# A change to a kernel

A Trainium2 kernel in Tile. Each change is traced through the code before it is run; then its result is given, and at the end why.

## The inputs

From the reference program:

~~~python
D_MODEL = 1024
BATCH = 1
SEQ = 512
DEPTH = 1
GRID_W = 64
CTX_LEN = 256
HG_HEADS = 4
HG_HEAD_DIM = 128
HG_WIDTH = HG_HEADS * HG_HEAD_DIM
DN_HEADS = 4
DN_HEAD_DIM = 128
DN_WIDTH = DN_HEADS * DN_HEAD_DIM
MIX_WIDTH = HG_WIDTH + DN_WIDTH
HG_CHUNK = 32
DN_CHUNK = 64
CONV_SIZE = 3
N_GROUPS = 4
EXPERTS_PER_GROUP = 4
N_EXPERTS = N_GROUPS * EXPERTS_PER_GROUP
TOP_K_IN_GROUP = 2
EXPERT_FF = 512
NORM_EPS = 1e-6
IN_SPLITS = [HG_WIDTH] * 5 + [DN_WIDTH] * 4 + [DN_HEADS] * 4
IN_COLS = sum(IN_SPLITS)
DEPTH_2 = 2
HEAD_DIM = 64
ROPE_THETA = 10000.0
Q_BLOCK = 128
EPS = 1e-6
N_MOD = 6
DIFF_HEADS = 4
DIFF_QK_DIM = HEAD_DIM
DIFF_V_DIM = 2 * HEAD_DIM
GQA_Q_HEADS = 8
GQA_KV_HEADS = 2
GQA_GROUP = GQA_Q_HEADS // GQA_KV_HEADS
ATTN_IN = DIFF_HEADS * (4 * DIFF_QK_DIM + DIFF_V_DIM) + (GQA_Q_HEADS + 2 * GQA_KV_HEADS) * HEAD_DIM
ATTN_OUT = DIFF_HEADS * DIFF_V_DIM + GQA_Q_HEADS * HEAD_DIM
SGU_DIM = D_MODEL
SGU_GROUPS = 4
SGU_CHUNK = 128
FFN_DIM = 2816
CONV_W = 3
def setup_inputs(seed=0):
    out = dict(first_inputs(seed))
    for name, value in second_inputs(seed + 1).items():
        if name != "x":
            out[name + "_2"] = value
    return out
def setup_inputs(seed=0):
    import zlib
    import numpy as np
    out = dict(_drawn_inputs(seed))
    spreads = {}
    factors = {'ctx': 3.984,
     'c_ctx': 6.634,
     'norm1_w': 7.722,
     'norm2_w': 6.238,
     'hg_norm_w': 8.0,
     'dn_norm_w': 8.0,
     'b_group': 8.0,
     'b_expert': 29.238,
     'final_norm_w': 2.741,
     'diff_lq1_2': 22.328,
     'diff_lq2_2': 3.477,
     'diff_lk2_2': 2.988,
     'diff_subln_2': 13.068,
     'gqa_q_norm_2': 8.0,
     'gqa_k_norm_2': 8.0,
     'sgu_b_s_2': 7.483,
     'ffn_conv_b_2': 19.026,
     'ffn_norm_2': 3.804,
     'diff_lk1_2': 8.0,
     'sgu_v_norm_2': 6.918}
    for name, (base, spread) in spreads.items():
        noise = np.random.default_rng([zlib.crc32(name.encode()), seed]).standard_normal(out[name].shape)
        drawn = base * np.exp(spread * noise) if base else spread * noise
        out[name] = jnp.asarray(drawn.astype(out[name].dtype))
    for name, factor in factors.items():
        out[name] = (out[name] * factor).astype(out[name].dtype)
    return out
~~~

## The kernel

This version passes the check below. Parts that the changes do not touch are left out, as marked.

~~~python
import math
from contextlib import ExitStack, contextmanager
from itertools import chain
import numpy as np
import concourse.bass as bass
import concourse.tile as tile
from concourse.bass import ds
from concourse import mybir
F32 = mybir.dt.float32
F32R = mybir.dt.float32r
BF16 = mybir.dt.bfloat16
I32 = mybir.dt.int32
# ... lines 13 to 18 left out
P = 128
D = 1024
KD = 8
T = 512
TC = 256
EPS = 1e-6
FFN = 2816
def const_arrays():
# ... lines 27 to 40 left out
    names, cols, off = {}, [], 0
    for k, v in cst.items():
        v = v.reshape(P, -1)
        names[k] = (off, v.shape[1])
        cols.append(v)
        off += v.shape[1]
    return names, np.ascontiguousarray(np.concatenate(cols, axis=1), dtype=np.float32)
# ... lines 48 to 90 left out
def feature_major(a):
    return np.asarray(a)[0].T.reshape(KD, P, -1).transpose(1, 0, 2)
def router_layout(inputs):
    w = np.zeros((P, KD, 32), np.float32)
    for n, o in (("w_group", 0), ("w_expert", 4)):
        a = np.asarray(inputs[n])[0].reshape(KD, P, -1).transpose(1, 0, 2)
        w[:, :, o:o + a.shape[2]] = a
    b = np.concatenate([np.asarray(inputs[n]).reshape(1, -1) for n in ("b_group", "b_expert")], axis=1)
    return w.reshape(P, -1), b
def in_turn(parts, most, every, fill=None, newest=False):
    parts, active, turn, more = iter(parts), [], 0, True
    while active or more:
        if more and len(active) < most and turn % every == 0 or not active:
            part = next(parts, None)
# ... lines 105 to 108 left out
        for part in list(active[::-1] if newest else active):
            if next(part, active) is active:
                active.remove(part)
        next(fill or iter(()), None)
    for _ in fill or ():
        pass
def side_by_side(*parts):
    parts = list(parts)
    while parts:
        parts = [p for p in parts if next(p, p) is not p]
        yield
def half_speed(steps):
    for _ in steps:
        yield
        yield
# ... lines 124 to 129 stand in the diff
    for f0 in (0, 11):
        for f in range(f0, f0 + 10, 2):
            up += [((f * P, 256),), ((FFN + f * P, 256),)]
        f = f0 + 10
# ... lines 134 to 141 stand in the diff
UNITS, UNIT_AT = weight_units(), {}
for _n, _us in UNITS.items():
    _o = 0
    for _k0, _nk, _cs in _us:
        UNIT_AT[_n, _k0, _nk, _cs] = _o
        _o += P * _nk * sum(c[1] for c in _cs)
def unit_layout(name, a):
    a = np.asarray(a)
    a = a.reshape(-1, *a.shape[-2:])
    out = []
    for k0, nk, cs in UNITS[name]:
        u = np.concatenate([a[:, k0 * P:(k0 + nk) * P, c:c + n] for c, n in cs], axis=2)
        out.append(u.reshape(len(a), nk, P, -1).transpose(0, 2, 1, 3).reshape(len(a), -1))
    return np.concatenate(out, axis=1)
class Weights:
# ... lines 157 to 160 left out
    def at(self, k0, nk, cols):
        o = UNIT_AT[self.name, self.k + k0, nk, tuple(cols)]
        s = slice(o, o + P * nk * sum(c[1] for c in cols))
# ... lines 164 to 168 left out
class Kern:
# ... lines 170 to 172 left out
        self.cp = pool("cp", 1)
        self.wp = pool("wp", 2)
        self.sp = pool("sp", 2)
        self.ps = pool("ps", 3, space=PSUM)
# ... lines 177 to 182 left out
    def phase(self, mm=0, split=4, raw=None):
        outer = self.scope, self.rawx
        with ExitStack() as self.scope:
            if mm:
                self.mmp = self.pool("mm", mm, space=PSUM)
# ... lines 188 to 195 left out
    def reload(self, t, spilled):
        for k in range(0, KD, 2):
            self.nc.sync.dma_start(t.bitcast(F32)[:, k:k + 2, :], spilled[:, k:k + 2, :])
        return t
    def pool(self, name, bufs=1, **k):
        return self.scope.enter_context(self.tc.tile_pool(name=name, bufs=bufs, side=self.side, **k))
    def split(self, hi, lo, src, hi_eng=None, lo_eng=None):
        nc = self.nc
        if hi_eng is None:
            nc.scalar.copy(hi, src)
# ... lines 206 to 208 left out
    def consts(self):
        nc = self.nc
        cst = self.cp.tile([P, CST.shape[1]], F32, name="cst")
        self.ident = cst[:, 0:P]
        for cols in (slice(0, P), slice(P, CST.shape[1])):
            nc.sync.dma_start(cst[:, cols], self.aps["cst"][:, cols])
            if cols.start == 0:
# ... lines 216 to 225 left out
    def router(self):
        nc = self.nc
        self.wr = self.cp.tile([P, KD, 32], F32, name="wr")
# ... lines 229 to 231 left out
    def rsqrt(self, dst, src, scale=1.0, eps=EPS):
        nc = self.nc
        nc.vector.tensor_scalar(dst, src, scale, eps, op0=ALU.mult, op1=ALU.add)
        nc.gpsimd.tensor_tensor(dst, dst, self.mhalf[:, :dst.shape[-1]], op=ALU.pow)
    def exp_ln(self):
        self.tc.keep_in_program_order(self.nc.scalar.preload_act_table_set("natural_log_exp_and_others"))
    def vectors(self):
        self.vflat = self.cp.tile([P, VEC_COLS], F32, name="vec")
        for cols in (slice(0, 32), slice(32, VEC_COLS)):
            self.nc.sync.dma_start(self.vflat[:, cols], self.aps["vec"][:, cols])
# ... lines 242 to 246 left out
    def silu_cols(self, name, name2):
        nc = self.nc
        cc = self.cp.tile([P, KD, 32], F32, name="cc_" + name)
        nc.vector.memset(cc, 0.0)
        for j, nme in enumerate((name, name2)):
# ... lines 252 to 254 left out
    def matvec_steps(self, cc, w, bias, out, chunks, pool=None, bufs=2, mm=False):
        nc = self.nc
        todo = iter([(ch, half) for ch in chunks for half in range(2)])
        def load():
            ch, half = next(todo, (0, None))
# ... lines 260 to 266 left out
        for ch in chunks:
            bank = lambda shape: self.mmp.tile(shape, F32, name="mm") if mm else \
# ... lines 269 to 276 left out
            ev = self.sp.tile([P, T], F32, name="sq", tag=f"sq{T}", bufs=3)
# ... lines 278 to 323 left out
        if ts.start in (None, 0):
# ... lines 325 to 327 left out
    def msq(self, accs, j0, nt, eps=EPS):
# ... lines 329 to 342 left out
        nt = r.shape[1]
# ... lines 344 to 367 left out
    def norm_mod(self, h, src, bs, w, mod, jsh, jsc, r):
        nc = self.nc
        hi, lo = h
        a = self.sp.tile([P, KD], F32, name="nma")
        nc.vector.scalar_tensor_tensor(a, mod[:, jsc * 8:jsc * 8 + 8, r], 1.0, w, op0=ALU.add, op1=ALU.mult)
        with self.phase():
            tp = self.pool("nm", 4)
            for i, b in enumerate(bs):
                ts = slice(i * 256, i * 256 + 256)
                for k in range(KD):
                    tmp = tp.tile([P, 256], F32, name="nmt")
                    nc.vector.scalar_tensor_tensor(tmp, src[:, k, ts], a[:, k:k + 1], b, op0=ALU.mult, op1=ALU.mult)
                    sh = mod[:, jsh * 8 + k, r:r + 1]
                    nc.scalar.activation(hi[:, k, ts], tmp, AF.Identity, bias=sh)
                    nc.vector.scalar_tensor_tensor(lo[:, k, ts], tmp, sh, hi[:, k, ts].bitcast(F32),
                                                   op0=ALU.add, op1=ALU.subtract)
        return h
    def scale_by(self, x, bs, w):
        for i, b in enumerate(bs):
            for k in range(KD):
                xk = x[:, k, i * 256:i * 256 + 256]
                self.nc.vector.scalar_tensor_tensor(xk, xk, w[:, k:k + 1], b, op0=ALU.mult, op1=ALU.mult)
    def weights(self, name, i=0):
        return Weights(self.aps, name, i)
    def load_raw(self, w, k0, nk, cols):
        n = sum(c[1] for c in cols)
# ... lines 394 to 400 left out
        self.nc.sync.dma_start(rawt[:, :nk * n], w.at(k0, nk, cols))
        return rawt
    def unit(self, w, k0, nk, cols):
        n = sum(c[1] for c in cols)
        rawt = self.early.pop(0) if self.early else self.load_raw(w, k0, nk, cols)
        pieces = []
        step = max(1, 1024 // n)
        for k in range(0, nk, step):
            m = min(step, nk - k)
            self.npiece += 1
            hi = self.wlp.tile([P, 1024], F32R, name="whi")
            lo = self.wlp.tile([P, 1024], F32R, name="wlo")
            src = rawt[:, k * n:(k + m) * n]
            he, le = self.split_on[self.npiece % len(self.split_on)]
            self.split(hi[:, :m * n], lo[:, :m * n], src, he, le)
            v = lambda t: t[:, :m * n].rearrange("p (k c) -> p k c", c=n)
            pieces.append((k, m, v(hi), v(lo)))
        return pieces
    def mm3(self, out, ahi, alo, bhi, blo, start, stop):
        nc = self.nc
        nc.tensor.matmul(out, ahi, bhi, start=start, stop=False)
        nc.tensor.matmul(out, ahi, blo, start=False, stop=False)
        nc.tensor.matmul(out, alo, bhi, start=False, stop=stop)
    def residual(self, x, gate, ob, p, ts=slice(None)):
        self.added = self.nc.vector.scalar_tensor_tensor(x[:, ob, ts], p, gate[:, ob, 0:1], x[:, ob, ts], op0=ALU.mult, op1=ALU.add)
    def gemm_feat(self, w, k0, nk, cols, h, t, halves=False):
        hhi, hlo = h
        ncb = sum(c[1] for c in cols) // P
        ps = [self.mmp.tile([P, t], F32, name="mm") for _ in range(ncb)]
        pieces = self.unit(w, k0, nk, cols)
        for ts in (slice(0, t // 2), slice(t // 2, t)) if halves else (slice(0, t),):
            for kp, m, whi, wlo in pieces:
                for cb in range(ncb):
                    cs = slice(cb * P, cb * P + P)
                    for k in range(m):
                        self.mm3(ps[cb][:, ts], whi[:, k, cs], wlo[:, k, cs], hhi[:, kp + k, ts], hlo[:, kp + k, ts],
                                 kp + k == 0, kp + k == nk - 1)
        return ps
    def out_proj(self, w, ahis, alos, x, gate, last=True, lead=None):
        nk_all = len(ahis)
        acc, bs = None, []
        for oc in range(4):
            p = [self.mmp.tile([P, T], F32, name="mm") for _ in range(2)]
            pieces = lead if lead and oc == 0 else \
                ((k0 + kp, m, whi, wlo) for k0 in range(0, nk_all, 8)
                 for kp, m, whi, wlo in self.unit(w, k0, min(8, nk_all - k0), [(oc * 256, 256)]))
            halves = (slice(0, 256), slice(256, 512)) if last and oc == 3 else (slice(0, T),)
            if len(halves) > 1:
                pieces = list(pieces)
            for ts in halves:
                for k0, m, whi, wlo in pieces:
                    for cb in range(2):
                        for k in range(m):
                            kk = k0 + k
                            self.mm3(p[cb][:, ts], whi[:, k, cb * P:cb * P + P], wlo[:, k, cb * P:cb * P + P],
                                     ahis[kk][:, ts], alos[kk][:, ts], kk == 0, kk == nk_all - 1)
                for cb in range(2):
                    ob = oc * 2 + cb
                    self.residual(x, gate, ob, p[cb][:, ts], ts)
                    if last:
                        acc = self.ssq_add(acc, x[:, ob, ts], ob, T, ts=ts)
                if len(halves) > 1:
                    bs.append(self.rstd(acc, ts.start // P, 2))
        return bs
    def proj_tok(self, w, c0, n, hs, halves=False):
        todo = []
        for h, nt, evac in hs:
            for j0 in range(0, nt, 2):
                todo.append((h, j0, evac, self.mmp.tile([P, 2, n], F32, name="mm")))
        pieces = self.unit(w, 0, KD, [(c0, n)])
        order = [(a, b) for a in todo for b in pieces] if halves else [(a, b) for b in pieces for a in todo]
        for ((hhi, hlo), j0, evac, p), (kp, m, whi, wlo) in order:
            for j in range(2):
                ts = slice((j0 + j) * P, (j0 + j + 1) * P)
                for k in range(m):
                    kk = kp + k
                    self.mm3(p[:, j, :], hhi[:, kk, ts], hlo[:, kk, ts], whi[:, k, :n], wlo[:, k, :n],
# ... lines 478 to 483 stand in the diff
        n = sum(c[1] for c in cols)
        for j0 in range(0, nt, 2):
            p = self.mmp.tile([P, 2, n], F32, name="mm")
            for kp, m, whi, wlo in pieces:
                for j in range(2):
                    ts = slice((j0 + j) * P, (j0 + j + 1) * P)
                    for k in range(m):
                        kk = kp + k
                        self.mm3(p[:, j, :], hhi[:, kk, ts], hlo[:, kk, ts], whi[:, k, :], wlo[:, k, :],
                                 kk == 0 and j == 0, kk == KD - 1 and j == 1)
            evac(j0, p)
            yield
    def new_h(self, pool, t=T):
        hi = pool.tile([P, KD, t], F32R, name=f"hhi{t}")
        lo = pool.tile([P, KD, t], F32R, name=f"hlo{t}")
        return hi, lo
    def to_feature(self, blocks, nt, h, w, done=()):
        nc = self.nc
        his, los, lead = [], [], []
        hhi, hlo = h
        for b, src in enumerate(blocks):
            if b % 4 == 0:
                lead += [(b + kp, m, whi, wlo) for kp, m, whi, wlo in self.unit(w.rows(b), 0, 4, [(0, 256)])]
# ... lines 507 to 511 left out
            hi, lo = (t[:, b, :].rearrange("p (a b) -> p a b", a=nt) for t in (hhi, hlo))
            self.split(hi, lo, p, None, self.nc.gpsimd if b in done else None)
            hi, lo = hhi[:, b, :], hlo[:, b, :]
            his.append(hi)
            los.append(lo)
        return his, los, lead
    def proj_feat(self, w, c0, ncb, hs):
        for h, t, evac in hs:
            for cb, p in enumerate(self.gemm_feat(w, 0, KD, [(c0, ncb * P)], h, t)):
# ... lines 521 to 530 stand in the diff
        nc.scalar.copy(f, p)
        t = pool.tile([P, 2, 256], F32, name="lft", bufs=2)
        nc.vector.scalar_tensor_tensor(t, f, -1.0, f, op0=ALU.mult, op1=ALU.min)
        nc.scalar.activation(t, t, AF.Exp)
        nc.scalar.activation(t, t, AF.Ln, bias=1.0)
        ls = t if lf is None else lf
        nc.vector.scalar_tensor_tensor(ls, f, 0.0, t, op0=ALU.min, op1=ALU.subtract)
        if lf is None:
            self.split(hi, lo, t)
        nc.gpsimd.tensor_sub(f, ls, f)
        nc.scalar.activation(k, f, AF.Exp)
    def hg_first(self, cp, hc, h, w, t, s0):
        nc = self.nc
        v = cp.tile([P, 2, 512], F32, name="cv")
        for d in range(2):
# ... lines 546 to 556 stand in the diff
                nc.tensor.matmul(p, self.c["lt" if d else "gt"], lf[:, j, :], start=True, stop=not other)
                if other:
                    nc.tensor.matmul(p, self.ones, lf[:, 1 - j, :], start=False, stop=True)
                e = cp.tile([P, 512], F32, name="cke", bufs=2)
                nc.scalar.activation(e, p, AF.Exp)
                nc.vector.tensor_mul(k[:, j, :], k[:, j, :], e)
            for half in range(2 - 2 * d):
                def ev(dst):
                    def f(j, ps):
                        nc.scalar.copy(dst[:, j:j + 2, half * 256:half * 256 + 256], ps)
                    return f
                self.proj_tok(w, 512 + half * 256, 256, [(hc, 2, ev(v)), (h, 4, ev(t["v"]))])
                yield
            p = self.ps.tile([P, 4, P], F32, name="aux", tag="aux")
            for hd in range(4):
                hs = slice(hd * P, hd * P + P)
                for j in range(2):
                    nc.tensor.matmul(p[:, hd, :], k[:, j, hs], v[:, j, hs], start=j == 0, stop=j == 1)
            nc.vector.tensor_copy(s0[:, d], p)
            yield
    def hg_gates(self, pool, h, w, t, ox):
        nc = self.nc
        for half in range(2):
            def ev(cb, p):
# ... lines 581 to 591 stand in the diff
        self.exp_ln()
        for hd in range(4):
            kd = pool.tile([P, 4, 2, P], F32, name="hkd", bufs=2)
            hl = [pool.tile([P, 4, 2, P], F32R, name="h" + n, bufs=2) for n in ("hi", "lo")]
            kq = t["kq"][:, hd]
            at = lambda x, j: x[:, j:j + 2].rearrange("p j d e -> p j (d e)")
            yield from self.proj_tok_steps(w, [(1536 + P * hd, P), (2048 + P * hd, P)], h, 4, lambda j, ps:
                                           self.forget_into(pool, ps, at(kd, j), None, at(hl[0], j), at(hl[1], j)))
            for d in range(2):
# ... lines 601 to 603 left out
                nc.scalar.copy(kq[:, 2 * d, :], p.rearrange("p a b -> p (a b)"))
# ... lines 605 to 620 left out
            heads[hd] = {"kd": [kd[:, :, d, :] for d in range(2)], "hi": [hl[0][:, :, d, :] for d in range(2)],
                         "lo": [hl[1][:, :, d, :] for d in range(2)], "kq": kq, "dg": dgt,
                         "v": t["v"][:, :, hd * P:hd * P + P]}
# ... lines 624 to 641 left out
    def hg_core(self, ready, s0, ox, fill=None):
        nc = self.nc
        cp = self.pool("hgk", 1)
# ... lines 645 to 650 left out
        heads = {}
        self.nmul = 0
        def head(h):
            if h not in heads:
                heads[h] = v = dict(ready(h))
# ... lines 656 to 658 left out
                for c in range(4):
                    nc.scalar.mul(v["att"][:, c, :], self.ident, v["dg"][:, c:c + 1])
            return heads[h]
        def finish(h):
            v = head(h)
            sq = cp.tile([P, 4, 2, P], F32, name="hss", bufs=1)
            for i in range(4):
                for d in range(2):
                    s, c = s0[:, d, h, :], i if d == 0 else 3 - i
                    nc.scalar.copy(sq[:, c, d, :], s)
# ... lines 669 to 678 left out
            self.head_out(cp, po, ox[:, :, h * P:h * P + P])
        def unit(h, pair, l0):
            v = head(h)
            kq, cs = v["kq"], slice(pair * 256, pair * 256 + 256)
            e = cp.tile([P, 3, 2, 2, P], F32, name="he", bufs=3)
            ls = range(l0, min(7, l0 + 2))
            for d in range(2):
                pa = ap.tile([P, 2, 2, P], F32, name="harg")
                for c2 in range(2):
                    pf = pa[:, c2].rearrange("p l t -> p (l t)")
                    nc.tensor.matmul(pf, v["hi"][d][:, pair * 2 + c2, :], ha[:, d, l0:l0 + 2, :], start=True, stop=False)
                    nc.tensor.matmul(pf, v["lo"][d][:, pair * 2 + c2, :], ha[:, d, l0:l0 + 2, :], start=False, stop=True)
                ed = e[:, 2 - 2 * d]
                nc.scalar.activation(ed.rearrange("p l c t -> p c l t"), pa, AF.Exp)
                for l in ls:
                    b = 64 >> l
                    view = lambda ap: ap.rearrange("p (n two b) -> p n two b", two=2, b=b)
                    to = lambda ap, by: bass.AP(tensor=ap.tensor, offset=ap.offset, ap=[ap.ap[0], ap.ap[1], [by + b, 2], ap.ap[3]])
                    el = [view(e[:, z, l - l0].rearrange("p c t -> p (c t)")) for z in (2 - 2 * d, 1 - d)]
                    self.nmul += 1
                    (nc.gpsimd if self.nmul % 3 == 0 else nc.vector).tensor_mul(to(el[1], 512), el[0], to(view(kq[:, d, cs]), T))
                if l0 == 6:
                    nc.vector.tensor_copy(v["g"][d][:, pair * 2:pair * 2 + 2].unsqueeze(2),
                                          ed[:, 1, :, (0 if d else P - 1):(1 if d else P)])
                    nc.vector.tensor_mul(v["ec"][d][:, cs].rearrange("p (c t) -> p c t", t=P), ed[:, 1],
                                         kq[:, 1, cs].rearrange("p (c t) -> p c t", t=P))
            yield
            yield
            psm = sp.tile([P, 2, 2, P], F32, name="hS")
            for l in ls:
                b = 64 >> l
                for c2 in range(2):
                    nc.tensor.matmul(psm[:, l - l0, c2, :], e[:, 1, l - l0, c2, :], to(view(e[:, 0, l - l0, c2, :]), 1024),
                                     start=True, stop=True)
            for l in ls:
                nc.vector.copy_predicated(v["att"][:, pair * 2:pair * 2 + 2, :],
                                          sb[:, l, :].unsqueeze(1).to_broadcast([P, 2, P]), psm[:, l - l0])
            if pair and l0 == 6:
                yield from finish(h)
        in_turn((unit(h, pair, l0) for h in range(4) for pair in range(2) for l0 in (0, 2, 4, 6)), 4, 1, fill)
# ... lines 719 to 755 left out
    def proj_ab(self, pool, w, h, t):
        nc = self.nc
        nt = t // P
        ab = pool.tile([P, nt, 16], F32, name="ab")
        tmp = pool.tile([P, t], F32, name="abt")
        def ev(cb, p):
            nc.scalar.copy(tmp, p)
# ... lines 763 to 768 left out
    def conv_tok(self, pool, dst, y, blk, nt, norm, scale=1.0):
# ... lines 770 to 785 left out
    def dn_conv(self, pool, w, h, t, which, dst, lat):
        nc = self.nc
        for half in range(2):
            def ev(cb, p):
                b = which * 4 + half * 2 + cb
                tap = lambda i, j: self.vec("dn_conv_w", (i * 3 + j) * 12 + b, (i * 3 + j) * 12 + b + 1)
                y = pool.tile([P, t], F32, name="cvy", bufs=3)
                nc.scalar.activation(y, p, AF.Identity, scale=tap(1, 1), bias=0.0)
                if lat:
                    yg = y.rearrange("p (r c) -> p r c", c=64)
                    pg = p.rearrange("p (r c) -> p r c", c=64)
                    for i in range(3):
                        for j in range(3):
                            if (i, j) == (1, 1):
                                continue
                            r0, r1 = max(0, 1 - i), min(8, 9 - i)
                            c0, c1 = max(0, 1 - j), min(64, 65 - j)
                            nc.vector.scalar_tensor_tensor(
                                yg[:, r0:r1, c0:c1], pg[:, r0 + i - 1:r1 + i - 1, c0 + j - 1:c1 + j - 1],
                                tap(i, j), yg[:, r0:r1, c0:c1], op0=ALU.mult, op1=ALU.add)
                else:
                    nc.vector.scalar_tensor_tensor(y[:, 1:], p[:, :t - 1], tap(1, 0), y[:, 1:],
                                                   op0=ALU.mult, op1=ALU.add)
                    nc.vector.scalar_tensor_tensor(y[:, :t - 1], p[:, 1:], tap(1, 2), y[:, :t - 1],
                                                   op0=ALU.mult, op1=ALU.add)
                hd = half * 2 + cb
                self.conv_tok(pool, dst[:, :, hd * P:hd * P + P], y, b, t // P, which < 2,
                              P ** -0.5 if which == 0 else 1.0)
# ... lines 814 to 822 left out
    DN_BUFS = {"r": 3, "e": 4, "a": 4, "at": 4, "ti": 4, "xi": 4, "y": 4, "xf": 3, "tb": 3, "res": 3, "qk": 2,
               "kd": 2, "vb": 2, "vn": 2, "oc": 1, "kkc": 4, "qkc": 4}
    def dn_chunk(self, pool, d, c, x, ab, s, po, finish=None, zero=False, last=False):
# ... lines 826 to 834 left out
        mmt = lambda: self.mmp.tile(full, F32, name="mm")
# ... lines 836 to 841 left out
        def set_blocks(dst, d, l, p, n):
            b = 64 >> l
            for o in range(0, P, 2 * b):
                rows, cols = slice(o + d * b, o + d * b + b), slice(o + b - d * b, o + 2 * b - d * b)
# ... lines 846 to 858 left out
        if ("kk", c) not in x:
            for n, l in (("kk", "kT"), ("qk", "qT")):
                if l in x:
                    p = mmt()
                    mm4(p, x[l][:, :, cs], x["kT"][:, :, cs])
                    dst = pool.tile(full, F32, name=f"dn{n}c", bufs=self.DN_BUFS[n + "c"])
# ... lines 865 to 867 left out
        nc.vector.tensor_mul(a, a, x["kk", c][0])
# ... lines 869 to 1008 left out
    def dn_core(self, op, xc, x, ab, s0, ox, fill=None):
        nc = self.nc
        cp = self.pool("dnk", 1)
# ... lines 1012 to 1015 left out
        def first(chunk):
# ... lines 1017 to 1047 left out
    def gather_slots(self, pool, oh, hh, name):
# ... lines 1049 to 1051 left out
        for k in range(KD):
# ... lines 1053 to 1059 left out
            dst = x[-1][:, k % 2].rearrange("p i n s -> p i (n s)")
            (nc.vector.tensor_copy if k % 4 == 3 else nc.scalar.copy)(dst, p)
        return x
    def hidden(self, pool, x, i, wg, wu, bufs=2):
        nc = self.nc
        pp = []
        for w in (wg, wu):
            p = self.mmp.tile([P, 512], F32, name="mm")
            for k0 in (0, 4):
                for kp, m, whi, wlo in self.unit(w, k0, 4, [(0, 512)]):
                    for k in range(m):
                        kk = k0 + kp + k
# ... lines 1072 to 1090 left out
    def down(self, pool, a, wd, ysd, slot, bufs=2):
        nc = self.nc
        ahi, alo = a
        py = [self.mmp.tile([P, 512], F32, name="mm") for _ in range(2)]
        for k0 in (0, 2):
            for kp, m, whi, wlo in self.unit(wd, k0, 2, [(0, D)]):
                k, kk = 0, k0 + kp
# ... lines 1098 to 1127 left out
    def moe(self, dp, hhi, late, ysd, x, bs, mod, fill):
# ... lines 1129 to 1136 left out
        with self.phase():
# ... lines 1138 to 1140 left out
            plg = self.mmp.tile([P, T], F32, name="mm")
            for i, b in enumerate(bs):
                j0, ts = 2 * i, slice(i * 256, i * 256 + 256)
# ... lines 1144 to 1151 left out
                        p = self.mmp.tile([P, 2, 2, P], F32, name="mm")
# ... lines 1153 to 1157 left out
            ev = self.sp.tile([P, T], F32, name="sq", tag=f"sq{T}", bufs=3)
# ... lines 1159 to 1195 left out
        mm = rp.tile([P, 4, 16], F32, name="mmask")
# ... lines 1197 to 1214 left out
        nc.vector.scalar_tensor_tensor(posm, pos, 1.0, mm, op0=ALU.add, op1=ALU.mult)
# ... lines 1216 to 1280 left out
    def moe_overflow(self, dp, hh, ysd, tw, posm, ovl):
# ... lines 1282 to 1285 left out
        with tc.If(nov > 0), self.phase():
# ... lines 1287 to 1294 left out
            with tc.For_i(0, nov) as i, self.phase():
# ... lines 1296 to 1306 left out
                w = lambda n: self.weights(n, e)
# ... lines 1308 to 1310 left out
    def rope(self, pool, x, nh, t0):
# ... lines 1312 to 1315 left out
        for j in range(4):
            xj = x[:, j].rearrange("p h (e two) -> p h e two", two=2)
# ... lines 1318 to 1322 left out
            nc.vector.tensor_add(x[:, j], x[:, j], t.rearrange("p h e two -> p h (e two)"))
# ... lines 1324 to 1333 left out
    def stack(self, pool, src, nt, both, name, bufs=4):
        nc = self.nc
        st = pool.tile([P, nt, 3, 64], F32R, name=f"st{nt}", bufs=2)
        nc.scalar.copy(st[:, :, 0, :], src)
# ... lines 1338 to 1341 left out
        for b in range(1 + both):
            o = pool.tile([P, nt * P], F32R, name=f"{name}{b}", bufs=bufs)
            for j0 in range(0, nt, 4):
# ... lines 1345 to 1348 left out
                (nc.vector.tensor_copy if b else nc.scalar.copy)(o[:, j0 * P:(j0 + n) * P],
# ... lines 1350 to 1367 left out
    def transpose_p(self, pool, p):
        nc = self.nc
        pt = pool.tile([P, 6, P], F32, name="pT", bufs=4)
        for a, n in ((0, 3), (3, 3)):
# ... lines 1372 to 1374 left out
            (nc.vector.tensor_copy if a else nc.scalar.copy)(pt[:, a:a + n, :], tp)
        return pt
    def attention_proj(self, kp, qp, hcs):
        nc = self.nc
        w = self.weights("attn_w_in_2")
        t = {}
        for pool, n, nt, width in ((kp, "k1", 6, 256), (kp, "k2", 6, 256), (kp, "va", 6, 512), (kp, "kv", 6, 256),
                                   (qp, "qa", 4, 512), (qp, "qb", 4, 512)):
            t[n] = pool.tile([P, nt, width], F32, name=n)
        t["q1"], t["q2"] = (t["qa"].rearrange("p j (h two e) -> p j h two e", two=2, e=64)[:, :, :, i, :] for i in range(2))
        hd = lambda ap: ap.rearrange("p j (h e) -> p j h e", e=64)
        kb = hd(t["kv"][:, :, 0:128])
        sc = self.pool("atmp", 1)
        self.rt = sc.tile([P, 512], F32, name="rt")
        nc.sync.dma_start(self.rt, self.aps["rope"])
# ... lines 1390 to 1423 stand in the diff
        cp = self.pool("acore", 1)
        self.scp = self.pool("asc", 2, space=PSUM)
        avp = self.pool("aav", 1, space=PSUM)
        lamv = cp.tile([P, 4, 64], F32, name="lamv")
        for i, n in enumerate(("diff_lq1_2", "diff_lk1_2", "diff_lq2_2", "diff_lk2_2")):
            nc.sync.dma_start(lamv[:, i, :], self.aps[n][0:1, :].partition_broadcast(P))
        sub = cp.tile([P, P], F32, name="subln")
# ... lines 1431 to 1439 left out
        heads = {}
        def head(i):
            if i in heads:
                return heads[i]
            if i < 4:
                if i % 2 == 0:
                    self.gk = self.stack(cp, t["kv"][:, :, i // 2 * 64:i // 2 * 64 + 64], 6, True, "kg", 1)
                heads[i] = {"qk": [(self.stack(cp, t["qb"][:, :, j * 64:j * 64 + 64], 4, False, "qs")[0], self.gk)
                                   for j in (2 * i, 2 * i + 1)],
                            "v": t["kv"][:, :, 128 + i // 2 * 64:192 + i // 2 * 64]}
            else:
                hs = slice((i - 4) * 64, (i - 3) * 64)
                heads[i] = {"qk": [(self.stack(cp, t[q][:, :, i - 4, :], 4, False, "qs")[0],
                                    self.stack(cp, t[k][:, :, hs], 6, True, "ks")) for q, k in (("q1", "k1"), ("q2", "k2"))],
                            "v": t["va"][:, :, (i - 4) * P:(i - 3) * P]}
            return heads[i]
        order = (0, 1, 4, 5, 6, 7, 2, 3)
        def unit(n, qt):
            i = order[n]
            hd = head(i)
            if qt == 0:
                hd["av"] = avp.tile([P, 4, P], F32, name="av")
                hd["sum"] = cp.tile([P, 4, 2], F32, name="asum", bufs=2)
            av, sm = hd["av"], hd["sum"]
            ps = [self.softmax_exp(cp, self.scores(q, k, qt), sm[:, qt, j:j + 1]) for j, (q, k) in enumerate(hd["qk"])]
            if qt == 0 and n < 7:
                head(order[n + 1])
            yield
            if i >= 4:
                c = cp.tile([P, 1], F32, name="drec", bufs=4)
                nc.vector.reciprocal(c, sm[:, qt, 1:2])
                nc.vector.scalar_tensor_tensor(c, c, nlam, sm[:, qt, 0:1], op0=ALU.mult, op1=ALU.mult)
                nc.vector.tensor_scalar(c, c, -1e35, None, op0=ALU.max)
                nc.scalar.mul(ps[1], ps[1], c)
                nc.gpsimd.tensor_add(ps[0], ps[0], ps[1])
                yield
                pt = self.transpose_p(cp, ps[0])
                yield
                yield
                for k in range(6):
                    nc.tensor.matmul(av[:, qt, :], pt[:, k, :], hd["v"][:, k, :], start=k == 0, stop=k == 5)
                if qt == 3:
                    self.diff_out(cp, t["qa"], i - 4, av, sm, sub)
                return
            pts = [self.transpose_p(cp, p) for p in ps]
            yield
            yield
            for k in range(6):
                for j, pt in enumerate(pts):
                    nc.tensor.matmul(av[j * 64:j * 64 + 64, qt, :], hd["v"][:, k, :], pt[:, k, :],
                                     start=k == 0, stop=k == 5, tile_position=(0, j * 64))
            if qt == 3:
                self.gqa_out(cp, t["qb"][:, :, i * P:i * P + P], av, sm)
        in_turn((unit(n, qt) for n in range(8) for qt in range(4)), 3, 1, None, True)
    def gqa_out(self, pool, o, av, sm):
# ... lines 1495 to 1501 left out
        nc.scalar.copy(o, p)
# ... lines 1503 to 1522 left out
    def sgu(self, x, h, hz, gate):
        nc = self.nc
        nt = T // P
        gp = self.pool("sgu", 1)
        ws = gp.tile([P, 4, P], F32, name="ws")
        nc.gpsimd.dma_start(ws, self.aps["sgu_w_s_2"][0].rearrange("g p q -> p g q"))
        vn = gp.tile([P, D], F32, name="vn")
        nc.gpsimd.dma_start(vn, self.aps["sgu_v_norm_2"][0:1, :].partition_broadcast(P))
        wst = gp.tile([P, 4, P], F32, name="wst")
        p = self.ps.tile([P, 4, P], F32, name="aux", tag="aux")
        for g in range(4):
# ... lines 1534 to 1543 stand in the diff
            nc.scalar.activation(junk, z[:, j, D:], AF.Square, accum_out=ss[:, j:j + 1])
        rs = gp.tile([P, nt], F32, name="grs")
        self.rsqrt(rs, ss, 1.0 / D)
        for j in range(nt):
            v = z[:, j, D:]
            nc.vector.scalar_tensor_tensor(v, v, rs[:, j:j + 1], vn, op0=ALU.mult, op1=ALU.mult)
            for half in range(2):
                p = self.ps.tile([P, 2, 256], F32, name="aux", tag="aux")
                for g in range(2):
                    gg = half * 2 + g
                    nc.tensor.matmul(p[:, g, :], wst[:, gg, :], z[:, j, D + gg * 256:D + gg * 256 + 256],
                                     start=True, stop=True)
                for g in range(2):
                    gg = half * 2 + g
# ... lines 1558 to 1560 left out
        w = self.weights("sgu_w_out_2")
        his, los, lead = self.to_feature([z[:, :, i * P:i * P + P] for i in range(KD)], nt, hz, w)
        return self.out_proj(w, his, los, x, gate, lead=lead)
    def conv_ffn(self, l, x, h, gate, fill=iter(())):
        nc = self.nc
        fp = self.pool("ffn", 2)
        hhi, hlo = h
        wu, wd = self.weights("ffn_w_up_2", l), self.weights("ffn_w_down_2", l)
        acc = None
        for half in range(2):
            ahis, alos = [], []
            nblk = 11
            f0 = half * nblk
            f = f0
            while f < f0 + nblk:
# ... lines 1576 to 1579 left out
                for ui, cols in enumerate(units):
                    pair = self.gemm_feat(wu, 0, KD, cols, h, T, f + ui == 0)
                    for cb in range(2):
# ... lines 1583 to 1590 left out
                        nc.scalar.activation(y, p, AF.Identity, scale=cw[1], bias=cb_)
# ... lines 1592 to 1595 left out
                        if isg:
                            sg = fp.tile([P, T], F32, name="csg", bufs=3)
                            nc.scalar.activation(sg, y, AF.Silu)
# ... lines 1599 to 1608 left out
                for _ in range(1 + (f < 8)):
                    next(fill, None)
            bs = self.out_proj(wd.rows(f0), ahis, alos, x, gate, half == 1)
        return bs
    def load_x(self, pool, src, t, name):
        x = name if pool is self.sp else pool.tile([P, KD, t], F32, name=name)
        acc = None
        for k in range(0, KD, 2):
# ... lines 1617 to 1620 left out
    def final_out(self, x, bs, w, out):
        nc = self.nc
        for i, b in enumerate(bs):
            ts = slice(i * 256, i * 256 + 256)
            for k in range(KD):
                nc.scalar.mul(x[:, k, ts], x[:, k, ts], w[:, k:k + 1])
            for k, n in ((0, 2), (2, 2), (4, 2), (6, 2)):
                xk = x[:, k:k + n, ts]
# ... lines 1629 to 1632 left out
                nc.sync.dma_start(out[:, k:k + n, ts], xk)
def build(tc, aps):
    nc = tc.nc
    with ExitStack() as ctx:
# ... lines 1637 to 1639 left out
        next(vectors)
        next(consts)
# ... lines 1642 to 1644 left out
        ada0 = lambda f, chunks, *a: f(cc2, K.weights("ada_w_2"), K.vec("ada_b_2", 0, 48), mod0, chunks, *a)
        w, w_mod = K.weights("w_in"), K.weights("w_mod")
# ... lines 1647 to 1649 left out
        hcd = [sd.tile([P, KD, TC], F32, name="hcd" + n) for n in ("hi", "lo")]
        ysd = sd.tile([T + P, D], F32, name="ysd")
        mn = K.vec("mix_norm_2", 0, 8)
        with K.phase():
            mp = K.pool("mix")
            oxh = mp.tile([P, 4, 512], F32, name="oxh")
            with ExitStack() as hstack:
                h = K.new_h(hstack.enter_context(tc.tile_pool(name="h", bufs=1, side="right")))
                with K.phase():
# ... lines 1659 to 1661 left out
                    with K.phase(4, 3):
                        hc = K.new_h(K.pool("hpc"), TC)
                        K.side = "right"
                        with K.phase():
                            xp = K.pool("xp")
                            with K.phase():
                                wm = K.matvec_steps(cc, w_mod, K.vec("b_mod"), mod, range(4), K.pool("mv"), 4)
                                next(wm)
                                xc, accc = K.load_x(xp, aps["ctx"], TC, "xcT")
                                next(consts)
                                next(vectors)
                                for _ in range(4):
                                    next(wm)
                                r = K.msq(accc, 0, 2)
                                K.pow_half(r)
                                for _ in wm:
                                    pass
                            K.norm_mod(hc, xc, [K.spread(r)], n1, mod, 0, 1, 1)
                        with K.phase():
                            K.side = None
                            K.split_on = [(None, None)]
# ... lines 1683 to 1689 stand in the diff
                            with tc.issue_after(K.loaded.ins):
                                K.router()
                                next(first)
                            K.side = None
                            wm = K.matvec_on_dve(K.pool("mv"), cc, w_mod, K.vec("b_mod"), mod, range(4, 7))
                            for _ in first:
                                next(wm, None)
# ... lines 1697 to 1699 left out
                        with K.phase():
# ... lines 1701 to 1703 left out
                            for _ in K.dn_ctx(mp, tp, hc, w, dnd):
                                next(lat, None)
                                next(wm, None)
# ... lines 1707 to 1709 left out
                    with K.phase(2, 2, 0):
                        heads = {}
                        prep = K.hg_prep(K.pool("hgt"), h, w, t, heads)
                        def ready(i):
                            while i not in heads:
                                next(prep)
                            return heads[i]
# ... lines 1717 to 1721 left out
                st = dstack.enter_context(tc.tile_pool(name="dst", bufs=1))
# ... lines 1723 to 1731 left out
            x = K.reload(xp.tile([P, KD, T], F32, name="xT"), aps["x"])
            with K.phase(4):
                h = K.new_h(K.pool("hp"))
                his, los, lead = K.to_feature([o[:, :, i * P:i * P + P] for o in (oxh, oxd) for i in range(4)], 4, h,
                                              K.weights("w_out"))
                cp = K.pool("hcp")
                z = cp.tile([P, D], F32, name="zero")
# ... lines 1739 to 1744 left out
                bs = K.out_proj(K.weights("w_out"), his, los, x, mod[:, 16:24, :], lead=lead)
        hstack = ExitStack()
        hhi = hstack.enter_context(tc.tile_pool(name="hh", bufs=1)).tile([P, 4, D], F32R, name="hthi")
        hc = [hhi.rearrange("p j (k t) -> p (j k) t", t=TC)[:, k:k + KD, :] for k in (0, KD)]
        def reload_hc():
            for a, b in zip(hc, hcd):
# ... lines 1751 to 1753 left out
        with K.phase():
            K.wlp = K.pool("wl", 4)
            with K.phase(5, 0, 4):
                K.moe(sd, hhi, reload_hc, ysd, x, bs, mod, lambda pool: ada0(K.matvec_steps, range(5, 6), pool, 2, True))
            qp, st = right(qstack, "qst"), right(astack, "astore")
            with K.phase(4, 0, 1):
                hl = K.pool("hp")
                K.side = "right"
                with K.phase():
# ... lines 1763 to 1768 left out
                    wn = K.sp.tile([P, KD], F32, name="wn")
# ... lines 1770 to 1772 left out
                t = K.attention_proj(st, qp, (hc, h))
# ... lines 1774 to 1777 left out
        with K.phase(4):
            hp = K.pool("hp")
            with K.phase():
                his, los, lead = K.to_feature([t[n][:, :, i * P:i * P + P] for n in ("qa", "qb") for i in range(4)], 4,
                                              K.new_h(K.pool("ho")), K.weights("attn_w_out_2"), range(4, 8))
                bs = K.out_proj(K.weights("attn_w_out_2"), his, los, x, mod0[:, 16:24, :], lead=lead)
                qstack.close()
            for l, mod in enumerate((mod0, mod1)):
# ... lines 1786 to 1790 left out
                with K.phase():
                    mv = K.pool("mv")
                    fill = chain(*(K.matvec_on_dve(mv, cc2, K.weights("ada_w_2", i), K.vec("ada_b_2", 48 * i, 48 * i + 48), m, chs, 2, 4)
# ... lines 1794 to 1821 left out
~~~

## The check

Each version is built for the chip and then run in the instruction-level simulator with its race detector on. The run must end, and the outputs must be finite and agree with the reference within bounds. A version can fail by a data race, a semaphore race, a deadlock, NaN or inf, wrong values, a read of memory that it has not written, or a refusal by the build. The simulator fills memory that was never written with NaN and refuses most reads of bytes that still belong to an earlier tile. Tile gives a tile its slot at its first write; tiles of one tag take their slots in the order in which the code first writes them, while other ready work may be reordered; a deadlock over slots is found when the kernel is built. The race detector takes semaphore waits and drains, with what follows from them, as order. Queue order serves between TensorE's matmuls and transposes, except in the row-tile case below; on another engine it does not order a compute instruction's write after an earlier compute instruction's read, whatever the distance. It also counts as data races, when nothing orders them, two engines on one PSUM bank and 32-partition quadrant, reads included; two matmuls from different row tiles of one tiling mode into one bank and quadrant; and two Pool instructions in which different Q7 cores both read or both write the same 16 partitions, the cores being counted from each operand's start partition. A wait on an engine's compute instruction covers its earlier compute instructions. Most reads of SBUF or PSUM bytes last written under another tensor's name are refused, padding included.

## Change 1, to the kernel above

~~~diff
--- before.py
+++ after.py
@@ -124,6 +124,7 @@
 def weight_units():
     cols = lambda n, width=256: [((c, width),) for c in range(0, n, width)]
     rows8 = lambda cs: [(0, KD, c) for c in cs]
+    wide = lambda starts: [(k, 4, ((c, 512),)) for c in starts for k in (0, 4)]
     out = [(k, 4, ((0, 256),)) for k in (0, 4)] + rows8(cols(D)[1:])
     mod = [(k, 4, c) for c in cols(6 * D, 512) for k in (0, 4)]
     up = []
@@ -134,8 +135,9 @@
         up.append(((f * P, P), (FFN + f * P, P)))
     heads = [((1536 + P * i, P), (2048 + P * i, P)) for i in range(4)]
     return {"w_mod": mod, "ada_w_2": mod, "w_out": out, "attn_w_out_2": out, "sgu_w_out_2": out,
-            "w_in": rows8(cols(4608) + heads + [((4624 - P, P),)]),
-            "attn_w_in_2": rows8(cols(2304)), "sgu_w_in_2": rows8(cols(2 * D)),
+            "w_in": rows8(cols(1024) + cols(4096)[10:] + heads + [((4624 - P, P),)]) + wide(range(1024, 2560, 512)) + wide([4096]),
+            "attn_w_in_2": rows8(cols(2304)[8:]) + wide(range(0, 2048, 512)),
+            "sgu_w_in_2": rows8(cols(1536)[4:]) + wide([0, 512, 1536]),
             "w_gate": [(k, 4, ((0, 512),)) for k in (0, 4)], "w_up": [(k, 4, ((0, 512),)) for k in (0, 4)],
             "w_down": [(k, 2, ((0, D),)) for k in (0, 2)], "ffn_w_up_2": rows8(up),
             "ffn_w_down_2": [(f + k, n, c) for f in (0, 11) for c in cols(D) for k, n in ((0, 8), (8, 3))]}
@@ -478,6 +480,17 @@
                              kk == 0 and j == 0, kk == KD - 1 and j == 1)
         for h, j0, evac, p in todo:
             evac(j0, p)
+    def proj_wide(self, w, c0, hs):
+        todo = [(h, j, evac, self.mmp.tile([P, 512], F32, name="mm")) for h, nt, evac in hs for j in range(nt)]
+        for k0 in (0, 4):
+            for kp, m, whi, wlo in self.unit(w, k0, 4, [(c0, 512)]):
+                for (hhi, hlo), j, evac, p in todo:
+                    ts = slice(j * P, j * P + P)
+                    for k in range(m):
+                        kk = k0 + kp + k
+                        self.mm3(p, hhi[:, kk, ts], hlo[:, kk, ts], whi[:, k, :], wlo[:, k, :], kk == 0, kk == KD - 1)
+        for h, j, evac, p in todo:
+            evac(j, p)
     def proj_tok_steps(self, w, cols, h, nt, evac):
         hhi, hlo = h
         pieces = self.unit(w, 0, KD, cols)
@@ -521,10 +534,7 @@
                 evac(cb, p)
     def tok_into(self, dst, h, w, c0, func=AF.Copy):
         nc = self.nc
-        for half in range(2):
-            def ev(j, ps):
-                nc.scalar.activation(dst[:, j:j + 2, half * 256:half * 256 + 256], ps, func)
-            self.proj_tok(w, c0 + half * 256, 256, [(h, dst.shape[1], ev)])
+        self.proj_wide(w, c0, [(h, dst.shape[1], lambda j, ps: nc.scalar.activation(dst[:, j, :], ps, func))])
     def forget_into(self, pool, p, k, lf=None, hi=None, lo=None):
         nc = self.nc
         f = pool.tile([P, 2, 256], F32, name="lff", bufs=2)
@@ -546,11 +556,10 @@
             lf = cp.tile([P, 2, 512], F32, name="clf", bufs=2)
             k = cp.tile([P, 2, 512], F32, name="ck", bufs=2)
             self.exp_ln()
-            for half in range(2):
-                hs = slice(half * 256, half * 256 + 256)
-                self.proj_tok(w, 1536 + 512 * d + half * 256, 256,
-                              [(hc, 2, lambda j, ps: self.forget_into(cp, ps, k[:, :, hs], lf[:, :, hs]))])
-                yield
+            two = lambda ap: ap.rearrange("p (a b) -> p a b", a=2)
+            self.proj_wide(w, 1536 + 512 * d,
+                           [(hc, 2, lambda j, ps: self.forget_into(cp, two(ps), two(k[:, j, :]), two(lf[:, j, :])))])
+            yield
             for j in range(2):
                 p = self.ps.tile([P, 512], F32, name="aux", tag="aux")
                 other = (d == 0) == (j == 0)
@@ -581,11 +590,8 @@
                 nc.scalar.activation(t["kq"][:, half * 2 + cb, 1, :], p, AF.Silu)
             self.proj_feat(w, half * 256, 2, [(h, T, ev)])
             yield
-        for half in range(2):
-            def evg(j, ps):
-                nc.scalar.activation(ox[:, j:j + 2, half * 256:half * 256 + 256], ps, AF.Silu)
-            self.proj_tok(w, 1024 + half * 256, 256, [(h, 4, evg)])
-            yield
+        self.tok_into(ox, h, w, 1024, AF.Silu)
+        yield
         self.gate_weight(pool, ox, "hg_norm_w")
     def hg_prep(self, pool, h, w, t, heads):
         nc = self.nc
@@ -1390,34 +1396,39 @@
         wq = sc.tile([P, 2, 64], F32, name="wqk")
         nc.gpsimd.dma_start(wq[:, 0, :], self.aps["gqa_q_norm_2"][0:1, :].partition_broadcast(P))
         nc.gpsimd.dma_start(wq[:, 1, :], self.aps["gqa_k_norm_2"][0:1, :].partition_broadcast(P))
-        def run(c0, dst, scale=1.0, halves=False):
+        def run(c0, dst, halves=False):
             nt = dst.shape[1]
             def ev(j, ps):
-                if scale != 1.0:
-                    nc.scalar.mul(dst[:, j:j + 2], hd(ps), scale)
-                else:
-                    nc.scalar.copy(dst[:, j:j + 2], ps)
+                nc.scalar.copy(dst[:, j:j + 2], ps)
             self.proj_tok(w, c0, 256, [(hcs[nt == 4], nt, ev)], halves)
+        def wide(c0, dsts, scale=1.0):
+            nt, n = dsts[0].shape[1], 512 // len(dsts)
+            def ev(j, ps):
+                for i, dst in enumerate(dsts):
+                    p = ps[:, i * n:i * n + n]
+                    if scale != 1.0:
+                        nc.scalar.mul(dst[:, j], p.rearrange("p (h e) -> p h e", e=64), scale)
+                    else:
+                        nc.scalar.copy(dst[:, j], p)
+            self.proj_wide(w, c0, [(hcs[nt == 4], nt, ev)])
         for a, b in ((0, 2), (2, 6)):
             run(2048, t["kv"][:, a:b], halves=a > 0)
             self.head_rms(sc, kb[:, a:b], b - a, 2, wq[:, 1, :])
             if a:
                 self.rope(sc, kb[:, a:b], 2, 0)
-                for i in range(2):
-                    run(1536 + 256 * i, t["qb"][:, :, 256 * i:256 * i + 256])
+                wide(1536, [t["qb"]])
                 qb = hd(t["qb"])
                 self.head_rms(sc, qb, 4, 8, wq[:, 0, :])
                 self.rope(sc, qb, 8, 0)
                 nc.scalar.mul(t["qb"], t["qb"], 0.125)
-                for i, n in enumerate(("q1", "q2")):
-                    run(256 * i, t[n], 0.125)
+                wide(0, [t["q1"], t["q2"]], 0.125)
+                for n in ("q1", "q2"):
                     self.rope(sc, t[n], 4, 0)
-            for i, n in enumerate(("k1", "k2")):
-                run(512 + 256 * i, t[n][:, a:b])
-                if a:
+            wide(512, [t[n][:, a:b] for n in ("k1", "k2")])
+            if a:
+                for n in ("k1", "k2"):
                     self.rope(sc, hd(t[n][:, a:b]), 4, 0)
-            for i in range(2):
-                run(1024 + 256 * i, t["va"][:, a:b, 256 * i:256 * i + 256])
+            wide(1024, [t["va"][:, a:b]])
         return t
     def attention_core(self, t):
         nc = self.nc
@@ -1534,10 +1545,13 @@
             nc.tensor.transpose(p[:, g, :], ws[:, g, :], self.ident)
         nc.vector.tensor_copy(wst, p)
         z = gp.tile([P, nt, 2 * D], F32, name="z")
-        for c0 in list(range(D, 2 * D, 256)) + list(range(0, D, 256)):
+        w = self.weights("sgu_w_in_2")
+        for c0 in (D, D + 256):
             def evac(j, ps):
                 nc.scalar.activation(z[:, j:j + 2, c0:c0 + 256], ps, AF.Gelu)
-            self.proj_tok(self.weights("sgu_w_in_2"), c0, 256, [(h, nt, evac)], c0 == D)
+            self.proj_tok(w, c0, 256, [(h, nt, evac)], c0 == D)
+        for c0 in (D + 512, 0, 512):
+            self.tok_into(z[:, :, c0:c0 + 512], h, w, c0, AF.Gelu)
         ss = gp.tile([P, nt], F32, name="gss")
         for j in range(nt):
             junk = gp.tile([P, D], F32, name="gjunk")
@@ -1683,7 +1697,6 @@
                             first = K.hg_first(K.pool("hgc"), hc, h, w, t, hs0)
                             K.side = "right"
                             with tc.issue_after(K.loaded.ins):
-                                next(first)
                                 next(first)
                                 x, acc = K.load_x(K.sp, aps["x"], T, t["kq"].rearrange("p h c t -> p (h c) t")[:, 0:KD, :])
                             K.norm_mod(h, x, K.rstds(acc, T), n1, mod, 0, 1, 0)
~~~

### Trace

1. Hunks in order.
- `weight_units`: `wide` emits units `(k, 4, ((c, 512),))`; tables for `w_in`, `attn_w_in_2` and `sgu_w_in_2` change.
- `proj_wide`: one `mm` PSUM tile `[P, 512]` per token block, two raw units per call.
- `tok_into`: one `proj_wide` replaces two `proj_tok` calls.
- `hg_first`: one wide projection per direction into `k` and `lf`, one yield fewer per direction.
- `hg_gates`: `tok_into(ox, h, w, 1024, AF.Silu)`, one yield fewer.
- `attention_proj`: `wide` for columns 0, 512, 1024 and 1536; `run` remains for 2048.
- `sgu`: columns 1024 and 1280 stay 256 wide; 1536, 0 and 512 go wide.
- `build`: one `next(first)` removed.

2. Does every requested unit exist in `UNIT_AT`? For `w_in`, `cols(1024)` gives 0, 256, 512, 768, and `cols(4096)[10:]` gives 2560 to 3840. The wide ones are 1024, 1536, 2048 and 4096, each at k0 = 0 and 4. Printed requests are:
- `half * 256` (0, 256) in `hg_gates`, and `512 + half * 256` (512, 768) in `hg_first`;
- `1536 + 512 * d`, giving 1536 and 2048, both wide;
- 1024 through `tok_into`, wide;
- the head pairs, kept.

The delta-net q, k and v columns start at 2560, 3072 and 3584, inside the 256-wide list. The gate starts at 4096. Its call is in left-out lines, and so is the last 128-column unit's. `at` forms `tuple([(c0, 512)])`, which equals `((c0, 512),)`, so the keys match in type.

3. `attn_w_in_2`: `cols(2304)[8:]` is 2048 alone, matched by `run(2048, ...)`. `wide(range(0, 2048, 512))` gives 0, 512, 1024, 1536, exactly the four calls. `sgu_w_in_2`: `cols(1536)[4:]` is 1024 and 1280, matching `(D, D + 256)`; 1536, 0 and 512 are wide. `unit_layout` walks the same table as `UNIT_AT`, and the column totals are unchanged, so host order and offsets agree.

4. Arithmetic of `proj_wide`. `unit(w, 0, 4, [(c0, 512)])` has n = 512 and `step = max(1, 1024 // 512)` = 2, hence pieces (0, 2) and (2, 2), each filling 1024 columns of `whi` and `wlo`. The raw tile is 4 * 512 = 2048 columns, the same as 8 * 256. First trip: kk = 0, start true on the hi-hi product only. Middle: k0 = 4, kp = 0, k = 0 gives kk = 4. Last: 4 + 2 + 1 = 7, stop true. Each kk from 0 to 7 is visited once. `hhi[:, kk, ts]` is a 128-token stationary operand; the moving operand is 512 columns, at the limit the Trainium skill gives.

5. Does a start flag erase a neighbour's sum? The Trainium skill's PSUM page says a first matmul clears written-bits over its whole 2 KiB bank in the quadrants written. Here `[P, 512]` fp32 is 2048 bytes, one bank, and holds a single accumulation group. Interleaving the groups over `todo` cannot clear another's bits.

6. Are there enough PSUM slots? Largest `todo`: 4 token blocks, so 4 tiles. `K.phase(4, 3)` and `K.phase(4, 0, 1)` give four `mm` slots; the phase opened by `K.phase(4)` for the tail gives four to `sgu`. In `hg_first`, `hc` needs 2. In attention, nt is 2 or 4. With four tiles first-written in order, each waits only for a predecessor whose ACT evacuation depends on finished matmuls, so no cycle arises inside a call.

7. Could `proj_wide` run where only two slots exist, or while another generator holds one? `K.phase(2, 2, 0)` visibly hosts `hg_prep`, whose `proj_tok_steps` is unchanged and takes one `[P, 2, n]` tile at a time. The callers of `hg_gates` and of the 4096 `tok_into` are in left-out lines. `next(lat, None)` beside `dn_ctx` sits inside `K.phase(4, 3)`. A `dn_ctx` tile held over a yield would leave three free; its reader could still go ahead unless that reader needs a later `mm` tile. The bodies are left out, so this remains an open risk rather than a fault.

8. Weight slots: a call takes four `whi`/`wlo` pairs, two per `unit`. With three buffers, the third piece takes the remaining slot and the fourth waits for piece 0, whose matmuls all precede in PE order. The list for k0 = 4 is built after the loop over k0 = 0 is written, so the release is already available.

9. `hg_first` shapes. `two(ps)` is `[P, 2, 256]`; `two(k[:, j, :])` and `two(lf[:, j, :])` are the same, matching `f` and the `lft` tile. Token j, columns 0 to 511 split as (a b), lands at the same addresses as before. `nt` = 2, so j = 0 and 1 fill all of `k` and `lf` before the cumulative matmuls read `lf[:, j, :]` and `lf[:, 1 - j, :]`. The lambda runs inside the call, so `k` and `lf` are this direction's tiles.

10. Yield count. Before, two `next(first)` ended after the d = 0 forget halves. Now one does. The `next(first)` after `K.router()` runs the cumulative part and the first v half, reading `h`, which `norm_mod` has written by then. The remaining yields fall from five to four, so `next(wm, None)` is called one time fewer. Whether `wm` is finished before its `mv` pool closes is in lines 1697 to 1699, left out. No printed line shows a loss.

11. Attention destinations. `t["q1"]` is `[P, 4, 4, 64]`; `dst[:, j]` is `[P, 4, 64]` and `p.rearrange("p (h e) -> p h e", e=64)` on 256 columns agrees. Columns 0 to 255 go to `q1`, 256 to 511 to `q2`, as before, with scale 0.125 once. `k1`/`k2` slices have width 256, `qb` and `va` 512. `hcs[nt == 4]` picks `hc` for a = 0 and `h` for a = 2. `rope` on q or k follows both evacuations, and every row it reads is written.

12. `self.early.pop(0)` returns a preloaded tile regardless of the request. The first units of attention (2048) and `sgu` (1024, 1280) are unchanged; how many are preloaded is left out. The consumers keep a 2048-column request in each case.

13. Engines and collisions. Evacuations in `tok_into`, `wide` and `forget_into` read PSUM on ACT only, fp32 into SBUF, which is legal. Each tile owns its bank, so ACT draining tile 0 touches no bank of a tile PE is filling; Tile orders the same-tile pair. `tok_into` for `z[:, :, c0:c0 + 512]` has `shape[1]` 4 and writes `z[:, j, ...]`; 1024 to 1535, 1536 to 2047, 0 to 511 and 512 to 1023 cover all of `z` before `Square` reads it.

14. Weighing: no printed line carries a fault. The riskiest new access is the fourth `mm` tile of `proj_wide` with all four slots taken; it is closed by the evacuations of earlier calls freeing each predecessor, since a call's own four tiles have four slots. What remains is the hidden interleaving with `dn_ctx`, and the undrained `wm` possibility. The forecast is that the version passes.

Verdict before the run: it passes the check (chance of passing: 75 in 100).

### Result

The version passed the check. It also gave the right result on a Trainium2 chip.

## Why change 1 passed

A near version read memory that it had not written, or went out of bounds:

~~~text
RuntimeError: Attempt to read data for sbuf tensor hhi512_97 (id: 14) accessed memory that's uninitialized
~~~

From that version to this one:

~~~diff
--- before.py
+++ after.py
@@ -1699,5 +1699,4 @@
                             with tc.issue_after(K.loaded.ins):
                                 next(first)
-                                next(first)
                                 x, acc = K.load_x(K.sp, aps["x"], T, t["kq"].rearrange("p h c t -> p (h c) t")[:, 0:KD, :])
                             K.norm_mod(h, x, K.rstds(acc, T), n1, mod, 0, 1, 0)
~~~

The fragile place is where the generator `first` stops relative to the writing of `h`. In `hg_first` the old d = 0 pass yielded twice in the forget loop, so two `next(first)` calls read only `hc`. `proj_wide` computes the whole 512 columns and `hg_first` yields once after it. A second resume therefore runs the cumulative matmuls and then `self.proj_tok(w, 512 + half * 256, 256, [(hc, 2, ev(v)), (h, 4, ev(t["v"]))])`, which reads `h`.

`h` is first filled by `K.norm_mod(h, x, K.rstds(acc, T), n1, mod, 0, 1, 0)`, which is written after those resumes. The near version keeps the second `next(first)` before it, and its only difference is that line. Its message names `hhi512_97`, the name `new_h` gives the 512-token hi tile, as uninitialized. The matmul reading it is likely the first v half's.

The passing version removes that call, so the first v half runs at the `next(first)` after `K.router()`, behind `norm_mod`. The deciding rule comes from the code and the message: a read emitted ahead of its writer has no data to wait for. The near version's effect on a chip was not run; its first v half would likely use stale bytes there.

The trace in hindsight. The forecast was right. Step 10 decided it: one `next(first)` now ends after the d = 0 forget, and the next comes after `h` is written. Its count holds: yields go from eight to six, and those left for the `wm` loop from five to four. Step 14, however, ranks the fourth `mm` tile as the riskiest access, while the near version broke on the read of `h` that step 10 had already closed. Steps 2, 7, 10 and 12 left points to unprinted lines, and step 8's "three buffers" leans on the unprinted body of `phase`. The pass settles in the simulator the doubts about the `dn_ctx` interleaving, the shortened `wm` loop and the preloaded tiles; the chip run also gave the right result.

To carry over. When a change merges loop trips that each held a `yield`, recount the `next` calls placed before a tensor's first write and check what the last of them now reads.
